# A change to a kernel

A Trainium2 kernel in raw Bass. Each change is traced through the code before it is run; then its result is given, and at the end why.

## The inputs

From the reference program:

~~~python
D_MODEL = 1024
BATCH = 1
SEQ = 512
DEPTH = 2
DEC_BATCH = 8
DEC_SEQ = 16
PAST_LEN = 256
CHUNK = 64
N_HEADS = 8
N_KV_HEADS = 2
HEAD_DIM = 64
GQA_GROUP = N_HEADS // N_KV_HEADS
ATT_WIDTH = N_HEADS * HEAD_DIM
KV_WIDTH = N_KV_HEADS * HEAD_DIM
IDX_HEADS = 8
IDX_DIM = 32
TOPK_MAX = 256
Q_BLOCK = 128
SGU_GROUPS = 4
SGU_CHUNK = 128
SGU_WIDTH = 512
SGU_GDIM = SGU_WIDTH // SGU_GROUPS
N_GROUPS = 4
EXP_PER_GROUP = 8
EXP_TOPK = 2
EXP_HIDDEN = 128
ROPE_THETA = 10000.0
EPS = 1e-6
IN_SPLITS = (ATT_WIDTH, KV_WIDTH, KV_WIDTH, IDX_HEADS * IDX_DIM, IDX_DIM, IDX_HEADS, SGU_WIDTH, SGU_WIDTH, D_MODEL, D_MODEL)
IN_OFFSETS = tuple(int(o) for o in np.cumsum(IN_SPLITS)[:-1])
IN_COLS = int(sum(IN_SPLITS))
kernel_name = 'hybrid_dsa_sgu_hmoe_stream_step'
_drawn_inputs = setup_inputs
def setup_inputs(seed: int = 0) -> dict:
    key = jax.random.key(seed)
    ks = jax.random.split(key, 23)
    def nrm(k, shape, scale):
        return scale * jax.random.normal(k, shape, jnp.float32)
    L, D = DEPTH, D_MODEL
    return {
        'x_prompt': nrm(ks[0], (BATCH, SEQ, D), 1.0),
        'x_sample': nrm(ks[1], (DEC_BATCH, DEC_SEQ, D), 1.0),
        'cache_k': nrm(ks[2], (L, DEC_BATCH, PAST_LEN, N_KV_HEADS, HEAD_DIM), 1.0),
        'cache_v': nrm(ks[3], (L, DEC_BATCH, PAST_LEN, N_KV_HEADS, HEAD_DIM), 1.0),
        'cache_kidx': nrm(ks[4], (L, DEC_BATCH, PAST_LEN, IDX_DIM), 1.0),
        'norm1': 1.0 + nrm(ks[5], (L, D), 0.02),
        'w_in': nrm(ks[6], (L, D, IN_COLS), D ** -0.5),
        'sgu_ln_g': 1.0 + nrm(ks[7], (L, SGU_WIDTH), 0.02),
        'sgu_ln_b': nrm(ks[8], (L, SGU_WIDTH), 0.02),
        'sgu_w': nrm(ks[9], (L, SGU_GROUPS, SGU_CHUNK, SGU_CHUNK), SGU_CHUNK ** -0.5),
        'sgu_b': 1.0 + nrm(ks[10], (L, SGU_GROUPS, SGU_CHUNK), 0.1),
        'w_pa': nrm(ks[11], (L, ATT_WIDTH, D), ATT_WIDTH ** -0.5),
        'w_pb': nrm(ks[12], (L, SGU_WIDTH, D), SGU_WIDTH ** -0.5),
        'w_out': nrm(ks[13], (L, D, D), D ** -0.5),
        'norm2': 1.0 + nrm(ks[14], (L, D), 0.02),
        'w_rg': nrm(ks[15], (L, D, N_GROUPS), D ** -0.5),
        'b_rg': nrm(ks[16], (L, N_GROUPS), 0.01),
        'w_re': nrm(ks[17], (L, D, N_GROUPS * EXP_PER_GROUP), D ** -0.5),
        'b_re': nrm(ks[18], (L, N_GROUPS * EXP_PER_GROUP), 0.01),
        'w_eg': nrm(ks[19], (L, N_GROUPS, EXP_PER_GROUP, D, EXP_HIDDEN), D ** -0.5),
        'w_eu': nrm(ks[20], (L, N_GROUPS, EXP_PER_GROUP, D, EXP_HIDDEN), D ** -0.5),
        'w_ed': nrm(ks[21], (L, N_GROUPS, EXP_PER_GROUP, EXP_HIDDEN, D), EXP_HIDDEN ** -0.5),
        'final_norm': 1.0 + nrm(ks[22], (D,), 0.02),
    }
def setup_inputs(seed=0):
    import zlib
    import numpy as np
    out = dict(_drawn_inputs(seed))
    spreads = {}
    factors = {'sgu_ln_b': 2.982, 'b_rg': 2.946, 'final_norm': 2.816}
    for name, (base, spread) in spreads.items():
        noise = np.random.default_rng([zlib.crc32(name.encode()), seed]).standard_normal(out[name].shape)
        drawn = base * np.exp(spread * noise) if base else spread * noise
        out[name] = jnp.asarray(drawn.astype(out[name].dtype))
    for name, factor in factors.items():
        out[name] = (out[name] * factor).astype(out[name].dtype)
    return out
~~~

## The kernel

This version passes the check below. Parts that the changes do not touch are left out, as marked.

~~~python
from contextlib import ExitStack
import numpy as np
import concourse.bass as bass
from concourse import mybir
F32, I32, U32 = mybir.dt.float32, mybir.dt.int32, mybir.dt.uint32
ALU = mybir.AluOpType
ACT = mybir.ActivationFunctionType
AX = mybir.AxisListType
P = 128
DEPTH, D = 2, 1024
SEQ, STREAMS, FRAMES, PAST = 512, 8, 16, 256
PT = SEQ // P
NT = PT + 1
ROWS = NT * P
KD = D // P
HEADS, KV, HD = 8, 2, 64
GQ = HEADS // KV
IH, ID = 8, 32
# ... lines 19 to 24 left out
K0, V0, QI0, KI0, WI0 = 512, 640, 768, 1024, 1056
QKV_W = 1064
# ... lines 27 to 29 left out
BLK = 512
TOPK_P, TOPK_S = 128, 68
KEYS = [P * (t + 1) for t in range(PT)] + [PAST + FRAMES]
MB_AT = [sum(KEYS[:t]) for t in range(NT)]
MB_W = sum(KEYS)
NEG = -3.3e38
# ... lines 36 to 46 left out
UNITS = EXPERTS + ALWAYS + 2 * REST
COLS_T = UNITS // 2
PLACES = 10
# ... lines 50 to 68 stand in the diff
EARLY = 1
PBUF = 4
SBANK = (0, 1, 6)
PROMPT_UNITS = [(t, j, g) for t in range(PT) for j in range(GQ) for g in range(KV)]
# ... lines 73 to 83 left out
def over(ap, n, axis, shape):
    return ap.unsqueeze(axis).broadcast_to(shape)
def build(nc, a, o):
    ctx = ExitStack()
    with ctx:
        def sb(name, shape):
            return ctx.enter_context(nc.sbuf_tensor(name, shape, F32))
# ... lines 91 to 94 left out
        xt = sb("xt", [P, KD, ROWS])
        qkv = sb("qkv", [P, NT, QKV_W])
        uv = sb("uv", [P, 2, NT, BLK])
# ... lines 98 to 102 left out
        scr = sb("scr", [P, 2048])
        ident = sb("ident", [P, P])
        tril = sb("tril", [P, P])
        rope_t = sb("rope_t", [P, NT, HD + ID])
        quad = sb("quad", [P, 2, P])
        pair = sb("pair", [P, 4, P])
        own = sb("own", [P, STREAMS])
        gain = sb("gain", [P, DEPTH, 2, KD])
# ... lines 111 to 117 stand in the diff
        more = sb("more", [P, 4096])
        counted = sb("counted", [P, (ALWAYS + 2 * REST) * (EXPERTS + 1)])
        ss, rs = stat[:, 0:5], stat[:, 5:10]
        mx, nmx, den, rden = (stat[:, 60 + PBUF * i:60 + PBUF * (i + 1)] for i in range(4))
        moments = stat[:, 18:28].rearrange("p (t c) -> p t c", c=2)
# ... lines 123 to 129 stand in the diff
        kis = att[:, :, :].rearrange("p a b -> p (a b)")[:, 1536:1536 + 2 * KEYS[PT]].rearrange(
            "p (s k) -> p s k", s=2)
        sgt_flat = sgt[:, :, :].rearrange("p a b -> p (a b)")
        qis = sgt_flat[:, 0:2048].rearrange("p (s h q) -> p s h q", s=2, h=IH)
        qt = sgt_flat[:, 0:2048].rearrange("p (j r) -> p j r", j=GQ)
        qts = sgt_flat[:, 0:2048].rearrange("p (s j q) -> p s j q", s=4, j=GQ)
        ki_rep = kt[:, :]
        qis_rep = mb[:, 0:1024].rearrange("p (h c d) -> p h c d", h=IH, c=4)
        kis_rep = mb[:, 1024:1152]
        ks_rep = [sgt_flat[:, 2048:2176], sgt_flat[:, 2176:2304]]
        def score(t):
            return mb[:, MB_AT[t]:MB_AT[t] + KEYS[t]]
# ... lines 142 to 167 left out
        wr = kt[:, 0:KD * 36].rearrange("p (k c) -> p k c", k=KD)
# ... lines 169 to 181 left out
        before = scr[:, 1728:1856]
# ... lines 183 to 206 left out
        xn2 = [uv[:, :, :, :].rearrange("p c t w -> p (c t w)")[:, D * t:D * (t + 1)] for t in range(NT)]
        xin = [xn2[q] for q in range(XBUF)]
        banks = [ctx.enter_context(nc.psum_tensor(f"bank{i}", [P, BLK], F32)) for i in range(8)]
# ... lines 210 to 223 left out
        x_over, y_over = sem("x_over"), sem("y_over")
        params, ln_loaded, wr_loaded = sem("params"), sem("ln_loaded"), sem("wr_loaded")
        kv_out, sguv_out = sem("kv_out"), sem("sguv_out")
# ... lines 227 to 233 stand in the diff
                 "sw_psum sw_done sg_psum sg_used sgt_psum sgt_done mg_gate mg_proj mg_sig mg_done "
# ... lines 235 to 241 stand in the diff
         sw_psum, sw_done, sg_psum, sg_used, sgt_psum, sgt_done, mg_gate, mg_proj, mg_sig, mg_done,
         mt_psum, mt_done, xo_psum, xo_done, r_psum, r_exp, r_sub, gu_psum, silu_done, h_done,
         xd_out, chosen_ready, count_psum, experts_known, onehot_ready, table_psum, table_ready,
# ... lines 245 to 268 left out
        def key_scores(eng, at):
            t = IDX_TILES[at]
            s = score(t)
            for h in range(IH):
                m = IH * at + h
                eng.wait_ge(idx_relu, m + 1)
                w = qkv[:, t, WI0 + h:WI0 + h + 1]
                r = relu_b[m % 2][:, 0:KEYS[t]]
                if h == 0:
                    ins = eng.tensor_scalar(s, r, w, None, ALU.mult)
                elif eng is nc.vector:
                    ins = eng.scalar_tensor_tensor(s, r, w, s, ALU.mult, ALU.add)
                else:
                    eng.tensor_scalar(r, r, w, None, ALU.mult).then_inc(weighted, 1)
                    eng.wait_ge(weighted, (IH - 1) * (at - 1) + h)
                    ins = eng.tensor_tensor(s, s, r, ALU.add)
                used, n = idx_use(m)
                ins.then_inc(used, 1)
                eng.wait_ge(used, n)
        @block.sync
        def _(sp):
            for l in range(DEPTH):
                sp.dma_start(gain[:, l, 0, :], a["norm1"][l].rearrange("(p k) -> p k", k=KD)).then_inc(s_gain, 16)
                sp.dma_start(gain[:, l, 1, :], a["norm2"][l].rearrange("(p k) -> p k", k=KD)).then_inc(s_gain, 16)
            for t in range(PT):
                sp.dma_start(x[:, t, :], a["x_prompt"][0, t * P:(t + 1) * P, :]).then_inc(s_x[t], 16)
            sp.dma_start(x[:, PT, :], a["x_sample"].rearrange("b t d -> (b t) d")).then_inc(s_x[PT], 16)
            with sp.Fori(0, DEPTH) as L:
                w_in = a["w_in"][L].rearrange("(p k) c -> p k c", k=KD)
                def load(u, dst, src):
                    sp.dma_start(dst, src).then_inc(slot[u % SLOTS], 16)
                def at(u):
                    return ring[:, u % SLOTS, :]
                def cols(u, c0, w=BLK):
                    load(u, at(u)[:, 0:KD * w].rearrange("p (k c) -> p k c", k=KD), w_in[:, :, c0:c0 + w])
# ... lines 304 to 311 left out
                for u in range(16):
                    if u >= SLOTS:
                        sp.wait_ge(unit_done, u - SLOTS + 1)
                    if u == PABU[0] + 1:
                        expert(0, EXPERTS * L)
                    if u == GAU[1] + 1:
                        sp.wait_ge(unit_done, VCU + 1)
                        sp.wait_ge(rows_sent, 1)
# ... lines 320 to 326 stand in the diff
                            load(u, at(u)[:, 512 + 256 * h:768 + 256 * h].rearrange("p (b d) -> p b d", b=STREAMS),
                                 a["cache_kidx"][L].rearrange("b (t p) d -> t p b d", p=P)[h])
                    elif u == UU:
# ... lines 330 to 363 left out
                for e, done in ((3, 13), (4, 14), (5, 14), (6, 15), (7, 15), (8, 16)):
                    sp.wait_ge(unit_done, done)
                    expert(e, EXPERTS * L + e)
                for t in range(NT):
                    sp.wait_ge(xn_ready, NT + t + 1)
                    sp.dma_start(xd[t * P:(t + 1) * P, :], xn2[t]).then_inc(xd_out, 16)
                sp.wait_ge(r_psum, 1)
# ... lines 371 to 380 left out
                with sp.If(sp.value_load(over_count[:, 0:1], min_val=0, max_val=OVER) != 0):
# ... lines 382 to 387 left out
                    sp.sem_inc(over_sent, 1)
# ... lines 389 to 394 left out
                for key in s_go:
                    sp.sem_inc(s_go[key], 1)
# ... lines 397 to 400 left out
            sp.dma_start(o[1].rearrange("b t d -> (b t) d"), x[:, PT, :]).then_inc(s_out, 16)
            sp.wait_ge(s_out, 16 * NT)
        @block.gpsimd
        def _(pool):
            def power(dst, src, scale, ready, n, out_sem, w=NT):
                pool.wait_ge(ready, n)
                pool.tensor_scalar(dst, src, scale, EPS, ALU.mult, ALU.add).then_inc(s_pool, 1)
                pool.wait_ge(s_pool, 1)
                pool.sem_clear(s_pool)
                pool.tensor_tensor(dst, dst, half[:, 0:w], ALU.pow).then_inc(out_sem, 1)
# ... lines 411 to 417 left out
            pool.dma_start(rope_t[:, :, :], a["rope"].rearrange("t p c -> p t c")).then_inc(s_rope, 16)
            pool.dma_start(yd[0:P, 0:HD + ID], a["rope"][0]).then_inc(y_over, 16)
# ... lines 420 to 440 left out
            pool.sem_inc(s_const, 1)
            pool.sem_clear(s_pool)
            with pool.Fori(0, DEPTH) as L:
# ... lines 444 to 446 left out
                for b in range(STREAMS):
                    q = slice(FRAMES * b, FRAMES * (b + 1))
# ... lines 449 to 454 stand in the diff
                            dst = o[2 + n][L][0, t * P:(t + 1) * P]
                            dst = dst if n == 2 else dst.rearrange("t g d -> t (g d)")
                        else:
# ... lines 458 to 471 stand in the diff
                pool.wait_ge(qk_psum, 1 + GQ)
                for g in range(KV):
                    c0 = K0 + HD * g
                    pool.tensor_copy(ks_rep[g].rearrange("p (c d) -> p c d", c=2),
                                     over(qkv[:, PT, c0:c0 + HD], 2, 1, [P, 2, HD])).then_inc(ks_rep_done, 1)
                for g in range(KV):
                    if g:
# ... lines 479 to 491 left out
                        pool.dma_start(o[8][L].rearrange("b t c -> (b t) c"), uv[:, 1, PT, :]).then_inc(sguv_out, 16)
                        pool.wait_ge(ks_psum, 7)
                    q = qkv[:, PT, 0:512].rearrange("p (j g d) -> p j g d", g=KV, j=GQ)[:, :, g, :]
                    pool.tensor_copy(qkv[:, 0:GQ, Q_REP:Q_REP + P].rearrange("p j (c d) -> p j c d", c=2),
                                     q.unsqueeze(2).broadcast_to([P, GQ, 2, HD])).then_inc(rep_done, 1)
                pool.wait_ge(kv_out, 48 * NT * L + 48 * NT)
                pool.wait_ge(sguv_out, 16 * L + 16)
                pool.sem_inc(rows_sent, 1)
                pool.wait_ge(s_psum, NAU)
# ... lines 501 to 508 stand in the diff
                def gather(b, q, landed_sem):
                    pool.tensor_copy(now[0][q], table[:, 0, bass.ds(b, 1)]).then_inc(s_pool, 1)
# ... lines 511 to 540 left out
        def _(pe):
            pe.wait_ge(s_ident, 1)
            idm = ident[:, :]
            def norm_transposes(phase, tiles):
                for t in tiles:
                    pe.wait_ge(xn_ready, NT * phase + t + 1)
                    for hf in range(2):
                        n = 2 * t + hf
                        if n >= 4:
                            pe.wait_ge(xt_done, 2 * NT * phase + n - 3)
                        for k in range(4):
                            mm = pe.transpose(banks[n % 4][:, k * P:(k + 1) * P],
                                              (xn2[t] if phase else xn[t % 2])[:, 4 * hf + k:D:KD], idm)
                        mm.then_inc(xt_psum, 1)
            with pe.Fori(0, DEPTH) as L:
# ... lines 556 to 559 left out
                def project(u, t, out, w=BLK):
                    rhs = unit(u)[:, 0:KD * w].rearrange("p (k c) -> p k c", k=KD)
                    for k in range(KD):
# ... lines 563 to 571 stand in the diff
                        pe.wait_ge(xt_done, 2 * t + 2)
                    if n >= 4:
                        pe.wait_ge(proj_free, n - 3)
                    w = QKV_W - KI0 if u == IU else BLK
                    mm = project(u, t, banks[4 + n % 4][:, 0:w], w)
                    mm.then_inc(proj_psum, 1)
# ... lines 578 to 584 stand in the diff
                for s in range(2):
                    for h in range(2):
                        mm = pe.transpose(banks[0][:, 256 * s + 128 * h:256 * s + 128 * h + 128],
# ... lines 588 to 596 stand in the diff
                                      ki_rep[:, t * P:(t + 1) * P], idm)
                mm.then_inc(kx_psum, 1)
                for j in range(2):
                    for t in range(PT):
                        mm = pe.transpose(banks[2 + j][:, t * P:(t + 1) * P],
                                          qkv[:, t, QI0 + P * j:QI0 + P * (j + 1)], idm)
# ... lines 603 to 608 stand in the diff
                        mm = pe.transpose(banks[1 + j][:, h * P:(h + 1) * P],
# ... lines 610 to 621 stand in the diff
                            mm = pe.matmul(out, qit[r, h // 4, t * P:(t + 1) * P], kit[r, 0:KEYS[t]],
                                           start=True, stop=True)
                        else:
# ... lines 625 to 641 stand in the diff
                        wait_unit(KCU)
                        pe.wait_ge(early_done, EARLY)
# ... lines 644 to 651 left out
                    else:
                        pe.wait_ge(ks_rep_done, g + 1)
                        mm = pe.transpose(banks[7][:, 0:P], ks_rep[g], idm)
                    mm.then_inc(ks_psum, 1)
                def stream_queries(g):
                    pe.wait_ge(ks_done, 6)
                    pe.wait_ge(rep_done, NT + 1 + g)
# ... lines 659 to 663 left out
                    if g:
                        pe.drain().then_inc(unit_done, 1)
# ... lines 666 to 692 left out
                def values(n):
# ... lines 694 to 705 left out
                    else:
                        if n == NPU + GQ - 1:
                            wait_unit(VCU)
# ... lines 709 to 720 left out
                def gate_step(t, k):
# ... lines 722 to 725 left out
                    if k < KD:
                        mm = pe.matmul(banks[7][:, :], xt[:, k, t * P:(t + 1) * P],
                                       unit(GAU[0])[:, k * BLK:(k + 1) * BLK], start=(k == 0), stop=(k == KD - 1))
                        if k == KD - 1:
                            mm.then_inc(early_psum, 1)
# ... lines 731 to 743 left out
                pe.drain().then_inc(unit_done, 1)
# ... lines 745 to 753 left out
                pe.drain().then_inc(unit_done, 1)
# ... lines 755 to 772 left out
                for n in range(2 * NT):
# ... lines 774 to 782 left out
                    if t == NT - 1:
                        mm.then_inc(unit_done, 1)
                    project(GBU[c], t, b[1][:, :]).then_inc(mg_gate, 1)
                    if t == NT - 1:
                        pe.drain().then_inc(unit_done, 1)
# ... lines 788 to 795 left out
                    if t == NT - 1:
                        pe.drain().then_inc(unit_done, 1)
                pe.wait_ge(mg_done, 2 * NT)
                for n in range(2 * NT):
                    t, hf = divmod(n, 2)
                    if n >= 4:
                        pe.wait_ge(mt_done, n - 3)
# ... lines 803 to 835 stand in the diff
                for m in range(2 * NT):
                    pe.wait_ge(onehot_ready, m + 1)
# ... lines 838 to 855 left out
                def hidden_across(z):
                    pe.transpose(banks[7][:, 0:P], hidden[z], idm).then_inc(ht_psum, 1)
# ... lines 858 to 917 left out
        def _(act):
            def squares(t, junk, done):
                act.activation(junk, x[:, t, :], ACT.Square, accum_out=ss[:, t:t + 1]).then_inc(done, 1)
            def rows(phase, t):
                if phase == 0 and t >= 2:
                    act.wait_ge(xt_psum, 2 * (t - 1))
                act.activation(xn2[t] if phase else xn[t % 2], x[:, t, :], ACT.Copy,
                               scale=rs[:, t:t + 1]).then_inc(xn_ready, 1)
            for t in range(NT):
                act.wait_ge(s_x[t], 16)
                squares(t, xt_flat[:, D * t:D * (t + 1)], s_squares)
            act.wait_ge(s_roots, 1)
            with act.Fori(0, DEPTH) as L:
# ... lines 931 to 954 stand in the diff
                    act.activation(dst, banks[1 + i][:, :], ACT.Copy).then_inc(kx_done, 1)
                act.wait_ge(kx_psum, 5)
                for c in range(4):
                    r = slice(ID * c, ID * c + ID)
# ... lines 959 to 964 stand in the diff
                        act.wait_ge(idx_psum, m + 1)
# ... lines 966 to 976 stand in the diff
                    if step < 2:
                        ins = act.activation(qkv[:, 2 * step:2 * step + 2, SK0[g]:SK0[g] + PAST],
                                             banks[7][:, :].rearrange("p (s k) -> p s k", s=2), ACT.Copy)
# ... lines 980 to 990 left out
                def probs_out(n):
                    t = ATT_UNITS[n][0]
                    act.wait_ge(pt_psum, n + 1)
                    if n >= PBUF:
                        act.wait_ge(pv_done, n - PBUF + 1 if n < NPU + GQ else NPU + 1)
                    w = KEYS[t] if t < PT else 3 * P
                    act.activation(probs_t[n % PBUF][:, 0:w], banks[2 + n % 2][:, 0:w], ACT.Copy).then_inc(pt_done, 1)
                def tile_out(t):
                    act.wait_ge(o_psum, t + 1)
                    act.activation(att[:, :, t * P:(t + 1) * P],
                                   banks[4 + t % 2][:, :].rearrange("p (j q) -> p j q", j=GQ), ACT.Copy).then_inc(o_done, 1)
                exps(0)
                for n in range(NAU):
                    if n in GATE_STEPS and GATE_STEPS[n][1] == KD:
                        t = GATE_STEPS[n][0]
                        act.wait_ge(early_psum, t + 1)
                        act.activation(early_gate[t], banks[7][:, :], ACT.Sigmoid).then_inc(early_done, 1)
# ... lines 1008 to 1017 left out
                for m in range(2):
                    act.wait_ge(sw_psum, m + 1)
                    act.activation(scr[:, 512 * m:512 * m + 512], banks[6 + m][:, :], ACT.Copy).then_inc(sw_done, 1)
                for t in range(NT):
                    act.wait_ge(sgt_psum, t + 1)
                    act.activation(sgt[:, :, t * P:(t + 1) * P],
                                   banks[4 + t % 4][:, :].rearrange("p (g q) -> p g q", g=SG), ACT.Copy).then_inc(sgt_done, 1)
# ... lines 1025 to 1031 left out
                    ins.then_inc(mg_sig, 1)
                for n in range(2 * NT):
                    t, hf = divmod(n, 2)
# ... lines 1035 to 1047 stand in the diff
                    act.activation(v, v, ACT.Exp).then_inc(r_exp, 1)
                act.wait_ge(table_ready, 1)
                def silu(b, z):
                    act.wait_ge(gu_psum, b + 1)
                    act.activation(hidden[z], banks[2 + z][:, 0:P], ACT.Silu).then_inc(silu_done, 1)
                def across_out(b, z):
                    act.wait_ge(ht_psum, b + 1)
                    act.activation(hidden_t[z], banks[7][:, 0:P], ACT.Copy).then_inc(ht_ready, 1)
# ... lines 1056 to 1076 left out
                for t in range(NT):
                    act.wait_ge(x_new, t + 1)
                    squares(t, xt_flat[:, D * t:D * (t + 1)], sq_done)
                next_layer(act, "act")
            for t in range(NT):
                act.activation(x[:, t, :], x[:, t, :], ACT.Copy, scale=rs[:, t:t + 1]).then_inc(s_fin_x, 1)
        @block.vector
        def _(dve):
            V = nc.vector
            count = [0]
            def then(ins):
                count[0] += 1
                ins.then_inc(dve_chain, 1)
                dve.wait_ge(dve_chain, count[0])
            def rows_transposed(phase, t, L):
                for hf in range(2):
                    n = 2 * t + hf
                    dve.wait_ge(xt_psum, 2 * NT * phase + n + 1)
                    V.tensor_tensor(xt[:, 4 * hf:4 * hf + 4, t * P:(t + 1) * P],
                                    banks[n % 4][:, :].rearrange("p (k q) -> p k q", k=4),
                                    gain[:, bass.ds(L, 1), phase, 4 * hf:4 * hf + 4].rearrange("p l k -> p (l k)").unsqueeze(2).broadcast_to([P, 4, P]),
                                    ALU.mult).then_inc(xt_done, 1)
            def rotate(t, c0, heads, d, table):
                h2 = d // 2
# ... lines 1101 to 1108 stand in the diff
                    ins = V.tensor_tensor(t2[:, :, z, :], src[:, :, 1 - z, :], over(sin, heads, 1, bc), ALU.mult)
                then(ins)
                V.tensor_tensor(src[:, :, 0, :], t1[:, :, 0, :], t2[:, :, 0, :], ALU.subtract)
                then(V.tensor_tensor(src[:, :, 1, :], t1[:, :, 1, :], t2[:, :, 1, :], ALU.add))
            def select(tiles):
                last = {t: count[0] for t in tiles}
                def step(t, make, *args, **kwargs):
                    dve.wait_ge(dve_chain, last[t])
                    make(*args, **kwargs).then_inc(dve_chain, 1)
                    count[0] += 1
                    last[t] = count[0]
                for r in range(TOPK_P // 8):
                    turn = [(t, score(t), bests[i], TOPK_P if t < PT else TOPK_S) for i, t in enumerate(tiles)]
                    turn = [u for u in turn if 8 * r < u[3]]
                    for t, s, best, k in turn:
                        step(t, V.max, best, s)
                    for t, s, best, k in turn:
                        if k - 8 * r < 8:
                            step(t, V.memset, best[:, k - 8 * r:8], SEL)
                    for t, s, best, k in turn:
                        step(t, V.match_replace, out=s, in_to_replace=best, in_values=s, imm_value=SEL)
                for t in tiles:
                    step(t, V.tensor_scalar, score(t), score(t), SEL, OFF, ALU.not_equal, ALU.mult)
                dve.wait_ge(dve_chain, count[0])
# ... lines 1133 to 1145 left out
            def dispatch(L):
# ... lines 1147 to 1151 left out
                V.nop().then_inc(chosen_ready, 1)
                dve.wait_ge(wr_loaded, 48 * L + 48)
# ... lines 1154 to 1175 left out
                src, dst, step = need, scan_a, 1
                while step < EXPERTS:
                    V.tensor_copy(dst[:, 0:step], src[:, 0:step])
                    then(V.tensor_tensor(dst[:, step:], src[:, step:], src[:, :EXPERTS - step], ALU.add))
                    src, dst, step = dst, (scan_b if dst is scan_a else scan_a), 2 * step
# ... lines 1181 to 1201 left out
                V.nop().then_inc(experts_known, 1)
# ... lines 1203 to 1209 left out
                V.nop().then_inc(table_ready, 1)
# ... lines 1211 to 1215 left out
            with dve.Fori(0, DEPTH) as L:
                count[0] = 0
                for t in range(NT):
                    rows_transposed(0, t, L)
# ... lines 1220 to 1232 stand in the diff
                        ins = V.tensor_tensor(qis[:, s, 4 * j:4 * j + 4, :],
                                              banks[1 + j][:, :].rearrange("p (h q) -> p h q", h=4),
                                              over(quad[:, s, :], 4, 1, [P, 4, P]), ALU.mult)
                    ins.then_inc(qis_done, 1)
                V.memset(score(0)[:, :], 0.0).then_inc(dve_chain, 1)
# ... lines 1238 to 1259 stand in the diff
                        then(V.bn_aggr(moments[:, t, :], bns))
                    if i == 2 * NT - 1:
                        V.nop().then_inc(ln_stat, 1)
                def masked_logits(n):
                    t = ATT_UNITS[n][0]
                    if n in QUERIES_AT:
                        g = QUERIES_AT[n]
                        dve.wait_ge(ks_psum, 7 + g)
                        for s in range(4):
                            V.tensor_tensor(qts[:, s, :, :], banks[7][:, :].rearrange("p (j q) -> p j q", j=GQ),
                                            over(pair[:, s, :], GQ, 1, [P, GQ, P]), ALU.mult).then_inc(qts_done, 1)
# ... lines 1271 to 1300 left out
                dve.wait_ge(slot[SU % SLOTS], landed(SU))
# ... lines 1302 to 1319 left out
                for n in range(2 * NT):
# ... lines 1321 to 1324 left out
                    t1 = scr[:, 1024 * (n % 2):1024 * (n % 2) + 512]
                    t2 = scr[:, 1024 * (n % 2) + 512:1024 * (n % 2) + 1024]
                    V.tensor_tensor(t1, early_gate[n] if n < EARLY else t1, b[2][:, :], ALU.mult)
                    then(V.tensor_tensor(t2, t2, b[3][:, :], ALU.mult))
                    if n == 2 * NT - 1:
# ... lines 1330 to 1345 stand in the diff
                    V.memset(r_, NEG)
                V.memset(ones, 1.0)
                then(V.tensor_scalar(before, tril[:, :], -1.0, 1.0, ALU.mult, ALU.add))
                dve.wait_ge(r_psum, 1)
# ... lines 1350 to 1371 left out
                V.tensor_tensor(e8, l8, m8e[:, :, 0:1].broadcast_to([P, NT, NE]), ALU.subtract).then_inc(r_sub, 1)
# ... lines 1373 to 1398 left out
                for t in range(NT):
# ... lines 1400 to 1405 left out
                    ins.then_inc(x_new, 1)
# ... lines 1407 to 1443 left out
~~~

## The check

Each version is built for the chip and then run in the instruction-level simulator with its race detector on. The run must end, and the outputs must be finite and agree with the reference within bounds. A version can fail by a data race, a semaphore race, a deadlock, NaN or inf, wrong values, a read of memory that it has not written, or a refusal by the build. The simulator fills memory that was never written with NaN and refuses most reads of bytes that still belong to an earlier tile.

## Change 1, to the kernel above

~~~diff
--- before.py
+++ after.py
@@ -50,19 +50,20 @@
 XBUF = 4
 MAGIC = 12582912.0
 BELOW = 0.4921875
-NORM2 = ((0, NT - 2), (NT - 2, NT - 1), (NT - 1, NT))
 YBUF = 2
 AT_TABLE = 1220
 AT_OVER = AT_TABLE + 2 * COLS_T
 AT_WIDE = AT_OVER + ALWAYS + 2 * REST + 1 + 2 * XBUF
 assert AT_WIDE + 3 * COLS_T <= sum(KEYS)
 NOWHERE = 1e6
-(QU, KU, IU, UU, VU, KCU, VCU, SU) = range(8)
+(KU, IU, QU, VU, UU, KCU, VCU, SU) = range(8)
 GAU, GBU, PABU = (8, 11), (9, 12), (10, 13)
 OUTU = (14, 15)
 IDX_TILES = (3, 1, 2, 4)
-HEAD_JOBS = range(3 * NT, 3 * NT + 2)
-TAIL_JOBS = {1: range(3 * NT + 2, 3 * NT + 5), 3: range(3 * NT + 5, 5 * NT)}
+PROJ_JOBS = [(u, t) for u in (KU, IU, QU, VU, UU) for t in range(NT)]
+IDX_AT = 2 * NT + 3
+IDX_PART = 4
+LAST_JOBS = IDX_AT + len(IDX_TILES) * (IH // IDX_PART)
 UNIT_DMAS = {u: 1 for u in range(16)} | {IU: 3, KCU: 4, VCU: 2, PABU[0]: 4, PABU[1]: 4}
 def landed(u):
     return 16 * sum(UNIT_DMAS[v] for v in range(u + 1) if v % SLOTS == u % SLOTS)
@@ -111,7 +112,7 @@
         rbias = sb("rbias", [P, NG + EXPERTS])
         sbias = sb("sbias", [P, 2, SG])
         corner = sb("corner", [P, SG, FRAMES])
-        stat = sb("stat", [P, 92])
+        stat = sb("stat", [P, 100])
         over_sum = stat[0:1, 57:58]
         over_past = stat[0:1, 58:59].bitcast(I32)
         over_new = stat[0:1, 59:60]
@@ -123,7 +124,7 @@
         lrs = stat[:, 28:33]
         half = stat[:, 33:38]
         bns = stat[:, 38:44]
-        bests = [stat[:, c:c + 8] for c in (44, 76, 84)]
+        bests = [stat[:, c:c + 8] for c in (44, 76, 84, 92)]
         var_e = stat[:, 52:57]
         qit = att[:, :, :].rearrange("p a b -> p (a b)")[:, 0:1024].rearrange("p (j r) -> p j r", j=2)
         kit = att[:, :, :].rearrange("p a b -> p (a b)")[:, 1024:1536]
@@ -227,7 +228,7 @@
         first = sem("arrived")
         arrived = first
         slot = [sem(f"slot{i}") for i in range(SLOTS)]
-        names = ("early_psum early_done idx_used_pool weighted ks_rep_done score_done unit_done rows_sent sq_done x_new rs_ready xn_ready "
+        names = ("early_psum early_done idx_used_pool weighted ks_rep_done score_done turned_idx unit_done rows_sent sq_done x_new rs_ready xn_ready "
                  "xt_psum xt_done proj_psum proj_free rope_done rep_done kx_psum kx_done qis_done idx_psum "
                  "idx_relu idx_used qk_psum qk_done s_psum p_raw p_exp p_ready pt_psum pt_done "
                  "pv_done o_psum o_done ks_psum ks_done qts_done ln_stat ln_rs ln_done swm_ready "
@@ -235,7 +236,7 @@
                  "mt_psum mt_done xo_psum xo_done r_psum r_exp r_sub gu_psum silu_done h_done "
                  "xd_out chosen_ready count_psum experts_known onehot_ready table_psum table_ready "
                  "xin_psum xin_ready ht_psum ht_ready turn over_free over_sent over_w y_ready y_psum dve_chain act_chain").split()
-        (early_psum, early_done, idx_used_pool, weighted, ks_rep_done, score_done, unit_done, rows_sent, sq_done, x_new, rs_ready, xn_ready,
+        (early_psum, early_done, idx_used_pool, weighted, ks_rep_done, score_done, turned_idx, unit_done, rows_sent, sq_done, x_new, rs_ready, xn_ready,
          xt_psum, xt_done, proj_psum, proj_free, rope_done, rep_done, kx_psum, kx_done, qis_done, idx_psum,
          idx_relu, idx_used, qk_psum, qk_done, s_psum, p_raw, p_exp, p_ready, pt_psum, pt_done,
          pv_done, o_psum, o_done, ks_psum, ks_done, qts_done, ln_stat, ln_rs, ln_done, swm_ready,
@@ -320,7 +321,7 @@
                         expert(1, EXPERTS * L + 1)
                         expert(2, EXPERTS * L + 2)
                     if u in (QU, KU):
-                        cols(u, u * BLK)
+                        cols(u, (QU, KU).index(u) * BLK)
                     elif u == IU:
                         cols(u, KI0, QKV_W - KI0)
                         for h in range(2):
@@ -449,6 +450,16 @@
                     pool.dma_start(sbias[q, 1, :], a["sgu_b"][L][:, 0:FRAMES].rearrange("g i -> i g")).then_inc(params, 16)
                     pool.dma_start(corner[q, :, :], a["sgu_w"][L][:, 0:FRAMES, 0:FRAMES].rearrange("g i j -> i g j")).then_inc(params, 16)
                 for t in range(NT):
+                    pool.wait_ge(turned_idx, t + 1)
+                    dst = ki_rep[:, t * P:(t + 1) * P] if t < PT else kis_rep
+                    if t == PT:
+                        pool.tensor_copy(qis_rep[:, :, :, :],
+                                         qkv[:, t, QI0:KI0].rearrange("p (h d) -> p h d", h=IH).unsqueeze(2).broadcast_to([P, IH, 4, ID]))
+                    pool.tensor_copy(dst.rearrange("p (c d) -> p c d", c=4),
+                                     over(qkv[:, t, KI0:KI0 + ID], 4, 1, [P, 4, ID])).then_inc(rep_done, 1)
+                key_scores(pool, 1)
+                pool.sem_inc(score_done, 1)
+                for t in range(NT):
                     pool.wait_ge(rope_done, t + 1)
                     for c0, w, n in ((K0, P, 0), (V0, P, 1), (KI0, ID, 2)):
                         if t < PT:
@@ -458,14 +469,6 @@
                             dst = o[5 + n][L]
                             dst = dst.rearrange("b t d -> (b t) d") if n == 2 else dst.rearrange("b t g d -> (b t) (g d)")
                         pool.dma_start(dst, qkv[:, t, c0:c0 + w]).then_inc(kv_out, 16)
-                    dst = ki_rep[:, t * P:(t + 1) * P] if t < PT else kis_rep
-                    if t == PT:
-                        pool.tensor_copy(qis_rep[:, :, :, :],
-                                         qkv[:, t, QI0:KI0].rearrange("p (h d) -> p h d", h=IH).unsqueeze(2).broadcast_to([P, IH, 4, ID]))
-                    pool.tensor_copy(dst.rearrange("p (c d) -> p c d", c=4),
-                                     over(qkv[:, t, KI0:KI0 + ID], 4, 1, [P, 4, ID])).then_inc(rep_done, 1)
-                key_scores(pool, 1)
-                pool.sem_inc(score_done, 1)
                 pool.wait_ge(unit_done, SU - SLOTS + 1)
                 pool.dma_start(ln_g, a["sgu_ln_g"][L].partition_broadcast(P)).then_inc(ln_loaded, 16)
                 pool.dma_start(ln_b, a["sgu_ln_b"][L].partition_broadcast(P)).then_inc(ln_loaded, 16)
@@ -501,8 +504,8 @@
                 pool.dma_start(wr[:, :, 0:NG], a["w_rg"][L].rearrange("(p k) c -> p k c", k=KD)).then_inc(wr_loaded, 16)
                 pool.dma_start(wr[:, :, NG:], a["w_re"][L].rearrange("(p k) c -> p k c", k=KD)).then_inc(wr_loaded, 16)
                 pool.dma_start(ids, a["ids"]).then_inc(wr_loaded, 16)
-                for t0, t1 in NORM2:
-                    power(rs[:, t0:t1], ss[:, t0:t1], 1.0 / D, sq_done, t1, rs_ready, t1 - t0)
+                for t in range(NT):
+                    power(rs[:, t:t + 1], ss[:, t:t + 1], 1.0 / D, sq_done, t + 1, rs_ready, 1)
                 pool.wait_ge(table_ready, 1)
                 pool.wait_ge(xd_out, 16 * NT)
                 pool.wait_ge(r_psum, 1)
@@ -563,9 +566,8 @@
                         mm = pe.matmul(out, xt[:, k, t * P:(t + 1) * P], rhs[:, k, :],
                                        start=(k == 0), stop=(k == KD - 1))
                     return mm
-                jobs = [(u, t) for u in (QU, KU, IU, UU, VU) for t in range(NT)]
                 def proj_job(n):
-                    u, t = jobs[n]
+                    u, t = PROJ_JOBS[n]
                     if t == 0:
                         wait_unit(u)
                     if u == QU:
@@ -578,7 +580,7 @@
                     if t == NT - 1 and u != IU:
                         pe.drain().then_inc(unit_done, 1)
                 norm_transposes(0, range(NT))
-                for n in range(3 * NT):
+                for n in range(2 * NT):
                     proj_job(n)
                 pe.wait_ge(xt_done, 2 * NT)
                 kidx = unit(IU)[:, 512:1024].rearrange("p (h s c) -> p h s c", h=2, s=2)
@@ -588,9 +590,9 @@
                                           kidx[:, h, s, :], idm)
                 mm.then_inc(kx_psum, 1)
                 pe.drain().then_inc(unit_done, 1)
-                for n in HEAD_JOBS:
+                for n in range(2 * NT, IDX_AT - 1):
                     proj_job(n)
-                pe.wait_ge(rope_done, NT)
+                pe.wait_ge(turned_idx, NT)
                 pe.wait_ge(rep_done, NT)
                 for t in range(PT):
                     mm = pe.transpose(banks[1][:, t * P:(t + 1) * P],
@@ -603,6 +605,7 @@
                     mm.then_inc(kx_psum, 1)
                 pe.wait_ge(kx_done, 1)
                 pe.transpose(banks[0][:, 0:P], kis_rep, idm).then_inc(kx_psum, 1)
+                proj_job(IDX_AT - 1)
                 for j in range(2):
                     pe.wait_ge(kx_done, 2 + j)
                     for h in range(4):
@@ -610,12 +613,15 @@
                                           qis_rep[:, 4 * j + h, :, :].rearrange("p c d -> p (c d)"), idm)
                     mm.then_inc(kx_psum, 1)
                 pe.wait_ge(kx_done, 5)
-                pe.wait_ge(qis_done, 2)
                 for at, t in enumerate(IDX_TILES):
+                    if t == PT:
+                        pe.wait_ge(qis_done, 2)
                     for h in range(IH):
                         m = IH * at + h
                         if m >= 4:
                             pe.wait_ge(idx_relu, m - 3)
+                        elif m in (1, 2):
+                            pe.wait_ge(qis_done, m)
                         out = banks[m % 4][:, 0:KEYS[t]]
                         if t < PT:
                             r = slice(ID * (h % 4), ID * (h % 4) + ID)
@@ -625,17 +631,23 @@
                             for s in range(2):
                                 mm = pe.matmul(out, qis[:, s, h, :], kis[:, s, :], start=(s == 0), stop=(s == 1))
                         mm.then_inc(idx_psum, 1)
-                    for n in TAIL_JOBS.get(at, ()):
-                        proj_job(n)
+                        if h % IDX_PART == IDX_PART - 1:
+                            proj_job(IDX_AT + m // IDX_PART)
                 pe.wait_ge(idx_relu, IH * len(IDX_TILES))
+                pe.wait_ge(rope_done, NT)
                 for t in range(PT):
                     mm = pe.transpose(banks[0][:, t * P:(t + 1) * P], qkv[:, t, K0:K0 + P], idm)
                 mm.then_inc(qk_psum, 1)
+                for j in range(GQ):
+                    if j == GQ - 1:
+                        proj_job(LAST_JOBS)
+                        pe.wait_ge(qk_done, 1)
+                    for t in range(PT):
+                        mm = pe.transpose(banks[(1 + j) % 4][:, t * P:(t + 1) * P], qkv[:, t, j * P:(j + 1) * P], idm)
+                    mm.then_inc(qk_psum, 1)
+                for n in range(LAST_JOBS + 1, 5 * NT):
+                    proj_job(n)
                 pe.wait_ge(proj_free, 5 * NT)
-                for j in range(GQ):
-                    for t in range(PT):
-                        mm = pe.transpose(banks[4 + j][:, t * P:(t + 1) * P], qkv[:, t, j * P:(j + 1) * P], idm)
-                    mm.then_inc(qk_psum, 1)
                 pe.wait_ge(qk_done, 1 + GQ)
                 def stream_keys(g, step):
                     if g == 0 and step == 0:
@@ -803,33 +815,33 @@
                     for k in range(4):
                         mm = pe.transpose(banks[n % 4][:, k * P:(k + 1) * P], uv[:, hf, t, k * P:(k + 1) * P], idm)
                     mm.then_inc(mt_psum, 1)
+                def route(t):
+                    pe.wait_ge(xt_done, 2 * NT + 2 * t + 2)
+                    for k in range(KD):
+                        mm = pe.matmul(banks[4][:, 36 * t:36 * t + 36], xt[:, k, t * P:(t + 1) * P], wr[:, k, :],
+                                       start=(k == 0), stop=(k == KD - 1))
+                    return mm
                 for n in range(2 * NT):
-                    c, t = divmod(n, NT)
+                    t, c = divmod(n, 2)
                     if t == 0:
                         wait_unit(OUTU[c])
                     if c == 0:
                         pe.wait_ge(mt_done, 2 * t + 2)
-                    if n >= 4:
-                        pe.wait_ge(xo_done, n - 3)
-                    project(OUTU[c], t, banks[4 + n % 4][:, :]).then_inc(xo_psum, 1)
+                    if n >= 3:
+                        pe.wait_ge(xo_done, n - 2)
+                    mm = project(OUTU[c], t, banks[5 + n % 3][:, :])
+                    mm.then_inc(xo_psum, 1)
                     if t == NT - 1:
                         pe.drain().then_inc(unit_done, 1)
-                    if n == 2 * NT - 2:
-                        norm_transposes(1, range(*NORM2[0]))
-                def route(tiles):
-                    for t in tiles:
-                        pe.wait_ge(xt_done, 2 * NT + 2 * t + 2)
-                        for k in range(KD):
-                            mm = pe.matmul(banks[4][:, 36 * t:36 * t + 36], xt[:, k, t * P:(t + 1) * P], wr[:, k, :],
-                                           start=(k == 0), stop=(k == KD - 1))
-                    return mm
-                pe.wait_ge(xo_done, 2 * NT - 1)
-                pe.wait_ge(wr_loaded, 48 * L + 48)
-                route(range(*NORM2[0]))
-                norm_transposes(1, range(*NORM2[1]))
-                route(range(*NORM2[1]))
-                norm_transposes(1, range(*NORM2[2]))
-                route(range(*NORM2[2])).then_inc(r_psum, 1)
+                    if t >= 2 and c == 0:
+                        if t == 2:
+                            pe.wait_ge(wr_loaded, 48 * L + 48)
+                        route(t - 2)
+                    if t >= 1 and c == 1:
+                        norm_transposes(1, (t - 1,))
+                route(NT - 2)
+                norm_transposes(1, (NT - 1,))
+                route(NT - 1).then_inc(r_psum, 1)
                 pe.wait_ge(chosen_ready, 1)
                 pe.matmul(banks[5][:, 0:NT * EXPERTS], before, scr[:, P:P + NT * EXPERTS], start=True, stop=True)
                 pe.matmul(banks[6][:, 0:NT * EXPERTS], ones, scr[:, P:P + NT * EXPERTS], start=True, stop=True).then_inc(count_psum, 1)
@@ -931,24 +943,24 @@
                 for t in range(NT):
                     rows(0, t)
                 def proj_out(n):
-                    u, t = divmod(n, NT)
+                    u, t = PROJ_JOBS[n]
                     act.wait_ge(proj_psum, n + 1)
                     b = banks[4 + n % 4]
-                    if u == 0:
+                    if u == QU:
                         ins = act.activation(qkv[:, t, 0:BLK].rearrange("p (j g d) -> p g j d", g=KV, j=GQ),
                                              b[:, :].rearrange("p (g j d) -> p g j d", g=KV, j=GQ), ACT.Copy)
-                    elif u == 1:
-                        ins = act.activation(qkv[:, t, BLK * u:BLK * u + BLK], b[:, :], ACT.Copy)
-                    elif u == 2:
+                    elif u == KU:
+                        ins = act.activation(qkv[:, t, K0:K0 + BLK], b[:, :], ACT.Copy)
+                    elif u == IU:
                         ins = act.activation(qkv[:, t, KI0:QKV_W], b[:, 0:QKV_W - KI0], ACT.Copy)
                     else:
-                        ins = act.activation(uv[:, u - 3, t, :], b[:, :], ACT.Gelu_apprx_tanh)
+                        ins = act.activation(uv[:, (UU, VU).index(u), t, :], b[:, :], ACT.Gelu_apprx_tanh)
                     ins.then_inc(proj_free, 1)
-                for n in range(3 * NT):
+                for n in range(2 * NT):
                     proj_out(n)
                 act.wait_ge(kx_psum, 1)
                 act.activation(kis[:, :, 0:PAST], banks[0][:, :].rearrange("p (s k) -> p s k", s=2), ACT.Copy).then_inc(kx_done, 1)
-                for n in HEAD_JOBS:
+                for n in range(2 * NT, IDX_AT - 1):
                     proj_out(n)
                 for i, dst in enumerate((kit, qit[:, 0, :], qit[:, 1, :])):
                     act.wait_ge(kx_psum, i + 2)
@@ -959,6 +971,7 @@
                     src = banks[0][r, 0:P].rearrange("p (s q) -> p s q", s=2)[:, :, FRAMES * c:FRAMES * c + FRAMES]
                     ins = act.activation(kis[r, :, PAST:PAST + FRAMES], src, ACT.Copy)
                 ins.then_inc(kx_done, 1)
+                proj_out(IDX_AT - 1)
                 for at, t in enumerate(IDX_TILES):
                     for h in range(IH):
                         m = IH * at + h
@@ -966,11 +979,15 @@
                         if m >= 2:
                             act.wait_ge(*idx_use(m - 2))
                         act.activation(relu_b[m % 2][:, 0:KEYS[t]], banks[m % 4][:, 0:KEYS[t]], ACT.Relu).then_inc(idx_relu, 1)
-                    for n in TAIL_JOBS.get(at, ()):
-                        proj_out(n)
+                        if h % IDX_PART == IDX_PART - 1:
+                            proj_out(IDX_AT + m // IDX_PART)
                 for i, dst in enumerate([kt[:, :]] + [qt[:, j, :] for j in range(GQ)]):
+                    if i == GQ:
+                        proj_out(LAST_JOBS)
                     act.wait_ge(qk_psum, i + 1)
-                    act.activation(dst, banks[0 if i == 0 else 3 + i][:, :], ACT.Copy).then_inc(qk_done, 1)
+                    act.activation(dst, banks[i % 4][:, :], ACT.Copy).then_inc(qk_done, 1)
+                for n in range(LAST_JOBS + 1, 5 * NT):
+                    proj_out(n)
                 def stream_keys(g, step):
                     act.wait_ge(ks_psum, 3 * g + step + 1)
                     act.wait_ge(kv_out, 48 * NT * L + 48 * NT)
@@ -1035,13 +1052,11 @@
                     act.wait_ge(mt_psum, n + 1)
                     act.activation(xt[:, 4 * hf:4 * hf + 4, t * P:(t + 1) * P],
                                    banks[n % 4][:, :].rearrange("p (k q) -> p k q", k=4), ACT.Copy).then_inc(mt_done, 1)
-                for i, (t0, t1) in enumerate(NORM2):
-                    for t in range(t0, t1):
-                        act.wait_ge(xo_done, NT + t + 1)
-                        squares(t, xn2[t], sq_done)
-                    act.wait_ge(rs_ready, i + 1)
-                    for t in range(t0, t1):
-                        rows(1, t)
+                for t in range(NT):
+                    act.wait_ge(xo_done, 2 * t + 2)
+                    squares(t, xn2[t], sq_done)
+                    act.wait_ge(rs_ready, t + 1)
+                    rows(1, t)
                 for m in range(2):
                     act.wait_ge(r_sub, m + 1)
                     v = (eg, e8)[m]
@@ -1101,8 +1116,8 @@
                 src = qkv[:, t, c0:c0 + heads * d].rearrange("p (h a i) -> p h a i", a=2, i=h2)
                 cos, sin = table[:, 0:h2], table[:, h2:d]
                 w = heads * d
-                t1 = scr[:, 0:w].rearrange("p (h a i) -> p h a i", a=2, i=h2)
-                t2 = scr[:, 1024:1024 + w].rearrange("p (h a i) -> p h a i", a=2, i=h2)
+                t1 = more[:, 0:w].rearrange("p (h a i) -> p h a i", a=2, i=h2)
+                t2 = more[:, 1024:1024 + w].rearrange("p (h a i) -> p h a i", a=2, i=h2)
                 bc = [P, heads, h2]
                 for z in range(2):
                     V.tensor_tensor(t1[:, :, z, :], src[:, :, z, :], over(cos, heads, 1, bc), ALU.mult)
@@ -1220,13 +1235,10 @@
                 dve.wait_ge(s_rope, 16)
                 dve.wait_ge(s_const, 1)
                 for t in range(NT):
-                    dve.wait_ge(proj_free, 2 * NT + t + 1)
-                    dve.wait_ge(xt_psum, 2 * NT)
-                    k_all = HEADS + KV
-                    rotate(t, 0, k_all, HD, rope_t[:, t, 0:HD])
+                    dve.wait_ge(proj_free, NT + t + 1)
                     rotate(t, QI0, IH + 1, ID, rope_t[:, t, HD:HD + ID])
                     V.tensor_scalar(qkv[:, t, WI0:QKV_W], qkv[:, t, WI0:QKV_W], IH ** -0.5, None,
-                                    ALU.mult).then_inc(rope_done, 1)
+                                    ALU.mult).then_inc(turned_idx, 1)
                 for j in range(2):
                     dve.wait_ge(kx_psum, 6 + j)
                     for s in range(2):
@@ -1238,22 +1250,25 @@
                 count[0] += 1
                 dve.wait_ge(dve_chain, count[0])
                 then(V.memset(score(0)[0:64, 64:P], OFF))
-                dve.wait_ge(rope_done, NT)
+                dve.wait_ge(turned_idx, NT)
                 key_scores(nc.vector, 0)
-                then(V.memset(score(IDX_TILES[0])[0:64, KEYS[IDX_TILES[0]] - 64:], NEG))
-                select(IDX_TILES[:1])
+                for t in range(NT):
+                    dve.wait_ge(proj_free, 2 * NT + t + 1)
+                    k_all = HEADS + KV
+                    rotate(t, 0, k_all, HD, rope_t[:, t, 0:HD])
+                    V.nop().then_inc(rope_done, 1)
                 key_scores(nc.vector, 2)
                 key_scores(nc.vector, 3)
                 dve.wait_ge(score_done, 1)
-                for t in IDX_TILES[1:]:
+                for t in IDX_TILES:
                     if t < PT:
                         ins = V.memset(score(t)[0:64, KEYS[t] - 64:], NEG)
                 then(ins)
-                select(IDX_TILES[1:])
+                select(IDX_TILES)
                 def ln_step(i):
                     t, what = divmod(i, 2)
                     if i == 0:
-                        dve.wait_ge(proj_free, 5 * NT)
+                        dve.wait_ge(proj_free, 4 * NT)
                     if what == 0:
                         then(V.bn_stats(bns, uv[:, 1, t, :]))
                     else:
@@ -1330,16 +1345,15 @@
                         dve.wait_ge(rows_sent, 1)
                     V.tensor_tensor(uv[:, c, t, :], t1, t2, ALU.add).then_inc(mg_done, 1)
                 def residual(n):
-                    c, t = divmod(n, NT)
+                    t, c = divmod(n, 2)
                     dve.wait_ge(xo_psum, n + 1)
                     xs = x[:, t, BLK * c:BLK * c + BLK]
-                    V.tensor_tensor(xs, xs, banks[4 + n % 4][:, :], ALU.add).then_inc(xo_done, 1)
-                for n in range(2 * NT - 1):
-                    residual(n)
-                for t in range(NT - 2):
-                    rows_transposed(1, t, L)
-                residual(2 * NT - 1)
-                rows_transposed(1, NT - 2, L)
+                    V.tensor_tensor(xs, xs, banks[5 + n % 3][:, :], ALU.add).then_inc(xo_done, 1)
+                for t in range(NT):
+                    residual(2 * t)
+                    residual(2 * t + 1)
+                    if t:
+                        rows_transposed(1, t - 1, L)
                 rows_transposed(1, NT - 1, L)
                 for w_, r_ in ((w16, r8), (w16e, r8e)):
                     V.memset(w_, NEG)
~~~

### Trace

1. Diff, in order.
- Constants: `NORM2` goes. Units become KU,IU,QU,VU,UU = 0..4. `PROJ_JOBS` has 25 entries, `IDX_AT` = 13, `LAST_JOBS` = 13 + 4*2 = 21.
- `stat` grows to 100 columns, and `bests` gains 92:100.
- Semaphore `turned_idx` is added.
- Sync: column offset by `(QU, KU).index(u)`.
- Pool: replicas and `key_scores(pool, 1)` move ahead of the kv DMAs; norm-2 `power` runs per tile.
- PE: jobs are spread through the index loop; query transposes use banks (1+j)%4; the output projection becomes tile-major on banks 5..7, with `route` interleaved.
- ACT: matching `proj_out` places, qk evacuation from banks i%4, per-tile norm 2.
- DVE: `rotate` scratch moves to `more`; index and q/k rotation split; one four-tile select; `ln_step` waits 4*NT; residuals are tile-major.

2. Unit order. KU loads columns 512..1023 and QU 0..511, as the names require. `proj_out` writes K0:K0+512 for KU, 0:512 for QU, and `(UU, VU).index(u)` gives uv 0 for UU, 1 for VU. `unit_done` counts: KU at job 4 (1), IU by the drain after the kidx transposes (2), QU at job 14 (3), VU at job 19 (4), UU at job 24 (5). This is unit order, so `u - SLOTS + 1` still names the right slot. The load lines for UU and VU are left out except `elif u == UU:`.

3. Do PE and ACT emit the jobs in one order? PE: 0..9, 10 and 11, 12 after the `kis_rep` transpose, 13..20 at m = 3,7,...,31, then 21 before j = 3, then 22..24. ACT: 0..9, 10..11, 12 after the kis copies, 13 + m//4 after the same relus, 21 before i = 4, then 22..24. Each job waits `proj_free` n-3; job 21 waits 18, and ACT has passed job 20 at m = 31. The lists agree and cover 25.

4. Banks 0..3 in the index phase. kx_psum runs 1 (kidx, bank 0), 2..4 (banks 1..3), 5 (bank 0), 6 and 7 (banks 1, 2, read by DVE). Index m = 0 writes bank 0 after `kx_done` 5. m = 1 waits `qis_done` 1 and m = 2 waits 2, exactly DVE's two reads. m = 3 writes bank 3, read by kx_done 4. From m = 4, `idx_relu` m-3 frees bank m%4. The moved `qis_done` wait opens no collision.

5. Rotation inputs. Index rotation of tile t waits `proj_free, NT + t + 1`, which is IU job NT+t; QI came with KU earlier. Its last instruction increments `turned_idx`; Pool and PE wait on that. The q/k rotation waits 2*NT+t+1, the QU job. It ends with `then(...)`, whose wait precedes `V.nop().then_inc(rope_done, 1)`. A nop's increment is no completion signal by itself, the Trainium skill's PSUM page says; here the chain wait before it supplies completion. PE waits `rope_done, NT` before the K and Q transposes, Pool before the DMAs.

6. Can the engines cycle? DVE finishes at = 0 (m 0..7), then needs proj_free 15, job 14, emitted at m = 7. ACT relu m = 8 needs use of m = 6, already given. m = 8..15 are consumed by Pool, which now does `key_scores` before waiting `rope_done`. DVE then takes m = 16..31. Every needed event lies upstream, so no cycle.

7. Does `rotate` in `more` overlap something live? It uses 0:640 and 1024:1664, inside 4096. The removed `xt_psum` wait is still covered, since DVE's own `rows_transposed` waited for all 2*NT. Later expert loads sit behind unit counts reached after the rotations. The aliases of `more` are left out; no printed line touches it in this phase.

8. Scores versus replicas. `score(3)` is mb 768:1280, overlapping `kis_rep` 1024:1152 and part of `qis_rep`. The first write waits `idx_relu` 1, behind PE's replica transposes. Pool's score(1), 128:384, waits idx_relu 9. Covered.

9. Select. Memsets run for t = 3, 1, 2; `then(ins)` waits the last one, and DVE's queue is strict FIFO per the Trainium skill's PSUM page. Four tiles index four `bests`; 92:100 fits `stat` exactly. For tile 4 at r = 8, 68-64 = 4, so columns 4:8 are filled. `ln_step` at 4*NT = 20 covers VU jobs 15..19.

10. qk banks. i = 0..4 reads 0,1,2,3,0; PE writes the same. The second bank-0 write waits `qk_done` 1. `idx_relu` 32 precedes all. `kt` overwrites `ki_rep`, and `qt` overwrites `qis`, only after qk_psum, behind PE's last reads.

11. Output projection. n = 2t+c on bank 5+n%3; n = 3 waits xo_done 1, n = 9 waits 7: the use three back. DVE `residual` uses the same index. ACT waits `xo_done` 2t+2, both halves of the tile.

12. Suspicion: `norm_transposes(1, (0,))` writes banks 0 and 1 at t = 1, c = 1, when PE has waited only `mt_done` 6 at most, while merge transposes 8 and 9 sit in those banks. It first waits `xn_ready` NT+1. ACT's `rows(1, 0)` follows all ten merge copies in its queue, so those reads are finished. Closed by `pe.wait_ge(xn_ready, ...)`. `squares` into `xn2` likewise follows mt_psum 10, so uv has been read.

13. xt reuse: DVE overwrites tile t-1 after its transposes, which PE issues after both projections of that tile. `route(t)` waits xt_done 2*NT+2t+2. DVE at trip 1 does residuals 2, 3, then tile 0; PE issues n = 3, then those transposes, then n = 4 and route(0): no mutual wait. At the end, route(3) follows residuals 8, 9; then tile 4. Bank 4 is not touched by projections, and its groups run one after another over distinct columns.

14. Norm-2 counts: the norm-2 `power` calls now raise `rs_ready` 5 times per layer instead of 3. ACT waits t+1, Pool issues one per tile with `half[:, 0:1]`. Any later absolute wait on `rs_ready` is in left-out lines.

15. Weighing: counts, banks and aliases close on printed lines. The riskiest new access is the early norm transpose into banks 0 and 1, closed by `xn_ready`; residual doubt lies in the hidden aliases of `more`. The forecast is a pass.

Verdict before the run: it passes the check (chance of passing: 82 in 100).

### Result

The version failed with a data race.

~~~text
RaceCondition: Single-core race (core 0)
READ(xt) without proper synchronization with prior op WRITE(xt) which is DVE instruction #7, but this READ is only synchronized with DVE instructions through #6.
Prior Instruction I-4359 : DVE TensorTensor wait:S[xt_psum]>=7 out=[dt.float32@xt_set+384:[[5120, 128], [640, 4], [1, 128]]] in=[dt.float32@bank2_set:[[512, 128], [1, 512]], dt.float32@gain_set:R[DVE_tmp_4340][[32, 128], [1, 4], [0, 128]]] op=AluOpType.mult  update:S[xt_done]++1
Current Instruction I-1367 :  PE Matmult out=[dt.float32@bank7_set:[[512, 128], [1, 512]]] in=[dt.float32@ring_set:[[16384, 128], [1, 512]], dt.float32@xt_set+384:[[5120, 128], [1, 128]]] start_tensor_calc=True stop_tensor_calc=False tile_size=(128, 128) tile_position=(0, 0) 
~~~

## Trying a fix

The message names PE's read of `xt` at +384, which is tile 3, k = 0, into `bank7`: job 3, now (KU, 3). The unsynchronized write is DVE instruction #7, the first half of tile 3, which waits `xt_psum` >= 7 and raises `xt_done` to 7. PE knows only #6, because the last bank wait in `norm_transposes(0, ...)`, at n = 9, asks for n-3 = 6. The job itself should ask for 2*3+2 = 8, but `if u == QU:` guards that wait. Reordering the units to KU,IU,QU,VU,UU moved it from jobs 0..4 to jobs 10..14, leaving tiles 3 and 4 unguarded in the first jobs. The repair must put the per-tile wait on the first projected unit, KU; every later job then inherits it through PE's order.

~~~diff
--- before.py
+++ after.py
@@ -571,5 +571,5 @@
                     if t == 0:
                         wait_unit(u)
-                    if u == QU:
+                    if u == KU:
                         pe.wait_ge(xt_done, 2 * t + 2)
                     if n >= 4:
~~~

Jobs 0..4 now wait `xt_done` 2, 4, 6, 8, 10, so each KU projection follows both DVE writes of its tile. DVE's ten writes need only transposes that PE has already issued, so no cycle arises, and no count or space changes. The printed banks, unit counts and norm-2 order appear consistent. A hidden second fault could still lie in left-out aliases of `more` or a later absolute wait on `rs_ready`; a pass is likelier. Chance of passing: 82 in 100.

The patched version passed the check.

The run confirms the cause: with the guard on `KU`, the check passes (the patched version was not run on a chip). The patch cures the fault at tiles 3 and 4 alike. Each KU job again waits for its own tile only, as the QU jobs did before the change, so neither the new unit order nor any overlap between tiles is given up. The printed code shows no other place with this slip.

## Why change 1 failed

The rule is that a read of `xt` on PE has to be ordered after DVE's write of that tile by a semaphore wait, and only the first unit projected has to carry it. The code gives this rule; the Trainium skill's overview adds that engines run in parallel and that unsynchronised access is a real hazard. Before the change QU ran first, so its guard covered every later unit through PE's order. On a chip PE could read the tile before DVE writes it (not run).

The trace in hindsight. Step 3 went wrong. It lists the order of jobs and says "Each job waits `proj_free` n-3", which jobs 0..3 do not, and it omits the `xt_done` wait in the same function. It took matching PE and ACT lists to settle the projections, and did not ask what makes `xt` ready for the first unit. Step 2 followed the renaming through the sync and ACT code, not through the unchanged `if u == QU:`.

The printed code showed it: `PROJ_JOBS` begins with KU, so running its first five jobs by hand, with the waits of `norm_transposes` beside them, finds the first unguarded reads, in jobs 3 and 4; the IU jobs of the same tiles, 8 and 9, also come before `pe.wait_ge(xt_done, 2 * NT)`.

Step 13 checked `xt_done` for norm 2 only. Step 15 was wrong that the counts close on printed lines, and so in its forecast: it named the early norm transpose as the riskiest new access and left the projections' reads of `xt` out of its weighing. The patched version passed, so the hidden aliases of `more`, where step 15 put its residual doubt, did not fail this check.

To carry over. When a change reorders jobs, check every unchanged condition that names the formerly first unit, and run each job of the new first unit by hand against the highest semaphore value its engine has already waited for; here job 0 alone would have shown nothing.
